# A change to a kernel

A Trainium2 kernel in Tile for eight cores. Each change is traced through the code before it is run; then its result is given, and at the end why.

## The inputs

From the reference program:

~~~python
D_MODEL = 1024
BATCH = 1
SEQ = 512
DEPTH = 2
GRID_W = 64
CTX_LEN = 256
HEAD_DIM = 64
N_HEADS = D_MODEL // HEAD_DIM
A_HEADS = 3 * N_HEADS // 8
A_KV = 2
B_HEADS = N_HEADS // 4
C_HEADS = N_HEADS - A_HEADS - B_HEADS
C_KV = 2
MIX_WIDTH = N_HEADS * HEAD_DIM
WINDOW = 128
A_BLOCK = 128
NA_KH = 8
NA_KW = 16
NA_QCOLS = 16
NA_SLAB = NA_QCOLS + NA_KW
C_BLOCK = 128
FFN_HIDDEN = ((8 * D_MODEL + 3 * 256 - 1) // (3 * 256)) * 256
ROPE_THETA = 10000.0
EPS = 1e-6
NEG_INF = -1e30
_IN_WIDTHS = (A_HEADS * HEAD_DIM, A_KV * HEAD_DIM, A_KV * HEAD_DIM,
              B_HEADS * HEAD_DIM, B_HEADS * HEAD_DIM, B_HEADS * HEAD_DIM,
              C_HEADS * HEAD_DIM, C_KV * HEAD_DIM, C_KV * HEAD_DIM)
IN_WIDTH = sum(_IN_WIDTHS)
IN_SPLIT_POINTS = tuple(int(v) for v in np.cumsum(_IN_WIDTHS)[:-1])
kernel_name = 'hymba_style_diffusion_hybrid_block'
_drawn_inputs = setup_float32
def setup_float32(seed: int = 0) -> dict:
    key = jax.random.key(0)
    ks = jax.random.split(key, 17)
    f32 = jnp.float32
    def nrm(k, shape, s):
        return jax.random.normal(k, shape, f32) * s
    return {
        'x': nrm(ks[0], (BATCH, SEQ, D_MODEL), 1.0),
        'c': nrm(ks[1], (BATCH, D_MODEL), 1.0),
        'ctx': nrm(ks[2], (BATCH, CTX_LEN, D_MODEL), 1.0),
        'c_ctx': nrm(ks[3], (D_MODEL,), 1.0),
        'w_mod': nrm(ks[4], (DEPTH, D_MODEL, 6 * D_MODEL), 0.5 * D_MODEL ** -0.5),
        'b_mod': nrm(ks[5], (DEPTH, 6 * D_MODEL), 0.01),
        'norm_attn': 1.0 + nrm(ks[6], (DEPTH, D_MODEL), 0.01),
        'norm_ffn': 1.0 + nrm(ks[7], (DEPTH, D_MODEL), 0.01),
        'w_in': nrm(ks[8], (DEPTH, D_MODEL, IN_WIDTH), D_MODEL ** -0.5),
        'qk_norm': 1.0 + nrm(ks[9], (DEPTH, 6, HEAD_DIM), 0.01),
        'sink': nrm(ks[10], (DEPTH, A_HEADS), 0.5),
        'rpb': nrm(ks[11], (DEPTH, B_HEADS, 2 * NA_KH - 1, 2 * NA_KW - 1), 0.1),
        'w_out': nrm(ks[12], (DEPTH, MIX_WIDTH, D_MODEL), MIX_WIDTH ** -0.5),
        'w_gate': nrm(ks[13], (DEPTH, D_MODEL, FFN_HIDDEN), D_MODEL ** -0.5),
        'w_up': nrm(ks[14], (DEPTH, D_MODEL, FFN_HIDDEN), D_MODEL ** -0.5),
        'w_down': nrm(ks[15], (DEPTH, FFN_HIDDEN, D_MODEL), FFN_HIDDEN ** -0.5),
    }
def setup_float32(seed=0):
    import zlib
    import numpy as np
    out = dict(_drawn_inputs(seed))
    spreads = {}
    factors = {'b_mod': 4.519, 'norm_attn': 8.0, 'norm_ffn': 8.0, 'qk_norm': 8.0, 'sink': 8.0, 'rpb': 8.0}
    for name, (base, spread) in spreads.items():
        noise = np.random.default_rng([zlib.crc32(name.encode()), seed]).standard_normal(out[name].shape)
        drawn = base * np.exp(spread * noise) if base else spread * noise
        out[name] = __import__('jax').numpy.asarray(drawn.astype(out[name].dtype))
    for name, factor in factors.items():
        out[name] = (out[name] * factor).astype(out[name].dtype)
    return out
def setup_inputs():
    return {k: jnp.asarray(v).astype(jnp.bfloat16) for k, v in setup_float32(0).items()}
~~~

## The kernel

This version passes the check below.

~~~python
import numpy as np
import ml_dtypes
import concourse.bass as bass
from concourse import mybir
AF = mybir.ActivationFunctionType
OP = mybir.AluOpType
AX = mybir.AxisListType.X
bf = mybir.dt.bfloat16
f16 = mybir.dt.float16
f32 = mybir.dt.float32
f32r = mybir.dt.float32r
ALL = ("core_a", "core_b", "hbm")
GROUPS = [list(range(8))]
NEG = -1e30
EPS = 1e-6
HT = (128, 128, 96)
def input_shard_spec():
    return {
        "w_gate": (None, None, ALL),
        "w_up": (None, None, ALL),
        "w_down": (None, ALL, None),
    }
def _tables():
    p = np.arange(128)
    d = p % 64
    q = (p // 64) * 64 + 63 - d
    cb = np.zeros((128, 384), np.float32)
    cb[:, 0:128] = np.eye(128)
    cb[:, 128:256] = 1.0
    cb[p, 256 + q] = 1.0
    cf = np.zeros((128, 256), np.float32)
    for m in range(128):
        if m % 64 < 32:
            cf[m + 32, m] = -1.0
        else:
            cf[m - 32, m] = 1.0
    cf[:, 128:256] = (p[:, None] // 64) == (p[None, :] // 64)
    t = np.arange(512)
    inv = 10000.0 ** (-np.arange(16, dtype=np.float32) / 16)
    ang = np.concatenate([(t // 64)[:, None] * inv, (t % 64)[:, None] * inv], -1).astype(np.float32)
    cs = np.zeros((3, 128, 1024), np.float32)
    cs[0, :, :512] = np.cos(ang)[:, d % 32].T
    cs[0, :, 512:] = np.sin(ang)[:, d % 32].T
    cs[1, :, :512] = 1.0
    cs[2] = cs[0]
    c = np.arange(896)
    bb = np.zeros((3, 128, 896), np.float32)
    bb[0] = np.where(np.abs(c[None] - 384 - q[:, None]) <= 128, 0, NEG)
    ws = np.clip(q % 64 - 8, 0, 48)[:, None]
    kc = (c % 64)[None]
    bb[1] = np.where((kc >= ws) & (kc < ws + 16), 0, NEG)
    pc = np.zeros((8, 128, 16), np.float32)
    for r in range(8):
        ty = 0 if r < 3 else (1 if r < 5 else 2)
        for l in range(2):
            pc[r, l * 6 + 2 * ty, l * 2] = 0.125
            pc[r, l * 6 + 2 * ty + 1, l * 2 + 1] = 1.0
            for h in range(2):
                if ty == 0:
                    pc[r, l * 6 + 2 * r + h, 4 + l * 2 + h] = 1.0
                else:
                    pc[r, :, 8 + l * 2 + h] = NEG
        pc[r, :, 12] = 1.0 if ty == 1 else 0.0
    b16 = ml_dtypes.bfloat16
    return cb.astype(b16), np.eye(128).astype(np.float16), cf, cs, bb.astype(b16), pc
def kernel(tc, ins, outs):
    nc = tc.nc
    V, A, T, G = nc.vector, nc.scalar, nc.tensor, nc.gpsimd
    cb_n, i16_n, cf_n, cs_n, bb_n, pc_n = _tables()
    cb_d = nc.inline_tensor(cb_n, "tcb")
    i16_d = nc.inline_tensor(i16_n, "ti16")
    cf_d = nc.inline_tensor(cf_n, "tcf")
    cs_d = nc.inline_tensor(cs_n, "tcs")
    bb_d = nc.inline_tensor(bb_n, "tbb")
    pc_d = nc.inline_tensor(pc_n, "tpc")
    pid = nc.sync.partition_id()
    memo = {}
    def table(vals):
        v = vals[0]
        for i in range(1, 8):
            if vals[i] != vals[i - 1]:
                if i not in memo:
                    memo[i] = pid >= i
                v = memo[i] * (vals[i] - vals[i - 1]) + v
        return v
    Q0 = [0, 128, 256, 640, 768, 1408, 1536, 1664]
    K0 = [384, 384, 448, 896, 1024, 1792, 1792, 1856]
    K1 = [384, 448, 448, 960, 1088, 1792, 1856, 1856]
    V0 = [512, 512, 576, 1152, 1280, 1920, 1920, 1984]
    V1 = [512, 576, 576, 1216, 1344, 1920, 1984, 1984]
    TYPE = [0, 0, 0, 1, 1, 2, 2, 2]
    from contextlib import ExitStack
    with ExitStack() as st:
        st.enter_context(nc.allow_non_contiguous_dma(reason="small tables"))
        P = st.enter_context(tc.sbuf_pool(name="pers", bufs=1))
        W = st.enter_context(tc.sbuf_pool(name="work", bufs=1))
        W2 = st.enter_context(tc.sbuf_pool(name="work2", bufs=2))
        W3 = st.enter_context(tc.sbuf_pool(name="work3", bufs=3))
        W4 = st.enter_context(tc.sbuf_pool(name="work4", bufs=4))
        DR = st.enter_context(tc.tile_pool(name="dram", bufs=1, space=bass.MemoryType.DRAM))
        PS = st.enter_context(tc.psum_pool(name="ps1", bufs=8))
        sync = nc.sync.dma_start
        def bank(dt=f32, n=512):
            return PS.tile([128, n], dt, name="bank", tag="bank")
        def pt(shape, dt, name, tag=None):
            return P.tile(shape, dt, name=name, tag=tag or name)
        st.enter_context(tc.manual_schedule(engines={
            mybir.EngineType.PE, mybir.EngineType.DVE, mybir.EngineType.Activation, mybir.EngineType.SP}))
        A.preload_act_table_set("natural_log_exp_and_others")
        def krows(ap):
            return ap.rearrange("(k p) c -> p k c", p=128)
        crow = pt([16, 128], bf, "crow")
        sync(out=crow[0:8, :], in_=ins["c"][0, :].rearrange("(k p) -> k p", p=128))
        nc.scalar.dma_start(out=crow[8:16, :], in_=ins["c_ctx"][:].rearrange("(k p) -> k p", p=128))
        brow = pt([96, 128], bf, "brow")
        nc.scalar.dma_start(out=brow[:], in_=ins["b_mod"][:, :].rearrange("l (j p) -> (l j) p", p=128))
        grow = pt([32, 128], bf, "grow")
        nc.scalar.dma_start(out=grow[0:16, :], in_=ins["norm_attn"][:, :].rearrange("l (j p) -> (l j) p", p=128))
        nc.scalar.dma_start(out=grow[16:32, :], in_=ins["norm_ffn"][:, :].rearrange("l (j p) -> (l j) p", p=128))
        cb = pt([128, 384], bf, "cb")
        sync(out=cb[:], in_=cb_d[:, :])
        wm0 = pt([128, 8, 256], bf, "wm0", "wm0")
        sync(out=wm0[:], in_=krows(ins["w_mod"][0])[:, :, bass.ds(pid * 256, 256)])
        xa = [None] * 3
        for s, src in ((2, ins["ctx"][0]), (0, ins["x"][0, 0:256]), (1, ins["x"][0, 256:512])):
            xa[s] = pt([128, 2, 1024], bf, f"xa{s}", f"x{s}")
            sync(out=xa[s][:], in_=src.rearrange("(t p) d -> p t d", p=128))
        i16 = pt([128, 128], f16, "i16")
        sync(out=i16[:], in_=i16_d[:, :])
        pc = pt([128, 16], f32, "pc")
        sync(out=pc[:], in_=pc_d[bass.ds(pid, 1)].rearrange("o p f -> (o p) f"))
        qkrow = pt([12, 64], bf, "qkrow")
        sync(out=qkrow[:], in_=ins["qk_norm"][:, :, :].rearrange("l j d -> (l j) d"))
        sinkc = pt([12, 1], bf, "sinkc")
        sync(out=sinkc[:], in_=ins["sink"][:, :].rearrange("l h -> (l h)").unsqueeze(1))
        rrow = pt([60, 31], bf, "rrow")
        for l in range(2):
            sync(out=rrow[30 * l:30 * l + 30, :],
                 in_=ins["rpb"][l, bass.ds(table([0, 0, 0, 0, 2, 2, 2, 2]), 2)].rearrange("h r j -> (h r) j"))
        def load_win(l):
            w = pt([128, 8, 384], bf, f"win{l}")
            src = krows(ins["w_in"][l])
            for h in range(2):
                queue(w[:, 4 * h:4 * h + 4, 0:128], src[:, 4 * h:4 * h + 4, bass.ds(table(Q0), 128)])
            for i, tb in enumerate((K0, K1, V0, V1)):
                queue(w[:, :, 128 + 64 * i:192 + 64 * i], src[:, :, bass.ds(table(tb), 64)])
            return w
        pending = []
        def queue(dst, src):
            pending.append((dst, src))
        def feed(gate, n=1):
            for i in range(min(n, len(pending))):
                dst, src = pending.pop(0)
                if i == 0:
                    e = dst
                    while len(e.shape) > 2:
                        e = e[:, 0]
                    V.tensor_copy(e[0:1, 0:1], gate)
                sync(out=dst, in_=src)
        win = [load_win(0)]
        cf = pt([128, 256], f32, "cf")
        queue(cf[:], cf_d[:, :])
        zd = DR.tile([60, 128], bf, name="zd")
        braw = []
        def load_bias(l):
            w = pt([128, 29, 64], bf, f"braw{l}", ("braw", "wm0")[l])
            for up in range(2):
                base = zd[:]
                src = bass.AP(base.tensor, base.offset + (30 * l + 1 - up) * 128,
                              [[1, 64], [128, 29], [1, 64]])
                queue(w[64 * up:64 * up + 64], src)
            braw.append(w)
        cs = pt([128, 1024], f32, "cs")
        queue(cs[:], cs_d[bass.ds(table(TYPE), 1)].rearrange("o p f -> (o p) f"))
        wm1 = pt([128, 8, 512], bf, "wm1", "wm")
        for h in range(2):
            queue(wm1[:, 4 * h:4 * h + 4], krows(ins["w_mod"][0])[:, 4 * h:4 * h + 4, bass.ds(pid * 512 + 2048, 512)])
        load_bias(0)
        bb = pt([128, 896], bf, "bb")
        queue(bb[:], bb_d[bass.ds(table(TYPE), 1)].rearrange("o p f -> (o p) f"))
        xrow = [pt([32, 1024], bf, f"xrow{s}", ("x3", "xr1", "xr2")[s]) for s in range(3)]
        for s, src in ((2, ins["ctx"][0, bass.ds(pid * 32, 32)]), (0, ins["x"][0, bass.ds(pid * 32, 32)]),
                       (1, ins["x"][0, bass.ds(pid * 32 + 256, 32)])):
            queue(xrow[s][:], src)
        def load_out(l):
            w = pt([128, 8, 1024], bf, f"wout{l}", "wout")
            for h in range(8):
                queue(w[:, h, :], ins["w_out"][l, 128 * h:128 * h + 128])
            return w
        def load_ffn(l):
            g = pt([128, 8, 352], bf, f"wg{l}")
            u = pt([128, 8, 352], bf, f"wu{l}")
            for w, n in ((g, "w_gate"), (u, "w_up")):
                for h in range(2):
                    queue(w[:, 4 * h:4 * h + 4], krows(ins[n][l])[:, 4 * h:4 * h + 4])
            d = pt([128, 3, 1024], bf, f"wd{l}")
            for h in range(2):
                queue(d[:, h, :], ins["w_down"][l, 128 * h:128 * h + 128])
            queue(d[0:96, 2, :], ins["w_down"][l, 256:352])
            return g, u, d
        load_bias(1)
        wout = [load_out(0)]
        wffn = [load_ffn(0)]
        I = cb[:, 0:128]
        ONES = cb[:, 128:256]
        J = cb[:, 256:384]
        epsc = pt([128, 1], f32, "epsc")
        V.memset(epsc[:], EPS)
        sg = pt([16, 128], f32, "sg")
        cc_ = pt([16, 128], f32, "cclamp")
        V.tensor_scalar(cc_[:], crow[:], -40.0, None, OP.max)
        A.activation(sg[:], cc_[:], AF.Exp, scale=-1.0)
        A.activation(sg[:], sg[:], AF.Ln, bias=1.0)
        A.activation(sg[:], sg[:], AF.Exp, scale=-1.0)
        sc = pt([16, 128], f32, "sc")
        V.tensor_tensor(sc[:], cc_[:], sg[:], OP.mult)
        sch = pt([16, 128], bf, "sch")
        V.tensor_copy(sch[:], sc[:])
        scl = pt([16, 128], bf, "scl")
        V.tensor_tensor(scl[:], sc[:], sch[:], OP.subtract)
        b = bank()
        T.matmul(b[:, 0:16], lhsT=sch[:], rhs=I[0:16, 0:16], start=True, stop=True)
        T.matmul(b[:, 16:32], lhsT=scl[:], rhs=I[0:16, 0:16], start=True, stop=True)
        sc4 = pt([128, 8, 4], bf, "sc4")
        V.tensor_copy(sc4[:].rearrange("p k (c s) -> p c s k", c=2),
                      b[:, 0:32].rearrange("p (c s k) -> p c s k", c=2, s=2))
        def gather(dst, src, ns):
            with tc.collective(replica_groups=GROUPS, shared_outs=[dst], sems=1) as cc:
                inc = cc.remote_dma_broadcast_einops(dst, src, remote_sem=cc.sems[0], repeat="R p f -> S p R f")
                cc.wait_inc(cc.sems[0], inc, acquire=[dst], expected_ns=ns)
        def a2a(dst, src, pat, ns):
            with tc.collective(replica_groups=GROUPS, shared_outs=[dst], sems=1) as cc:
                inc = cc.remote_dma_broadcast_einops(dst, src, remote_sem=cc.sems[0], rearrange=pat)
                cc.wait_inc(cc.sems[0], inc, acquire=[dst], expected_ns=ns)
        vecs = pt([128, 128], f32, "vecs")
        def modulation(w, nj, tag, l, v0, nfeed=0):
            b = bank()
            for j in range(nj):
                for k in range(8):
                    T.matmul(b[:, 4 * j:4 * j + 4], lhsT=w[:, k, j * 128:(j + 1) * 128], rhs=sc4[:, k, :],
                             start=(k == 0), stop=(k == 7))
            m4 = pt([128, nj, 4], f32, f"m4{tag}")
            V.tensor_copy(m4[:], b[:, 0:4 * nj].rearrange("p (j s) -> p j s", j=nj))
            mine = pt([128, nj, 2], f32, f"mmine{tag}")
            V.tensor_tensor(mine[:], m4[:, :, 0:2], m4[:, :, 2:4], OP.add)
            feed(mine[0:1, 0, 0:1], nfeed)
            allm = pt([128, 8, 2 * nj], f32, f"mall{tag}")
            gather(allm[:], mine[:].rearrange("p j s -> p (j s)"), 1000)
            yield
            mv = pt([128, 2, nj, 8], f32, f"mv{tag}")
            bv = vecs[:, 48 * l + 8 * v0:48 * l + 8 * v0 + 8 * nj].unsqueeze(1).broadcast_to([128, 2, 8 * nj])
            V.tensor_tensor(mv[:].rearrange("p s v d -> p s (v d)"),
                            allm[:].rearrange("p r (j s) -> p s (r j)", s=2), bv, OP.add)
            for v, off in ((1, 96), (4, 112)):
                if v0 <= v < v0 + nj:
                    gv = vecs[:, off + 8 * l:off + 8 * l + 8].unsqueeze(1).broadcast_to([128, 2, 8])
                    V.scalar_tensor_tensor(mv[:, :, v - v0, :], mv[:, :, v - v0, :], 1.0, gv, OP.add, OP.mult)
            for v in range(nj):
                M[l, v0 + v] = mv[:, :, v, :]
            yield
        M = {}
        def mvec(l, s, v):
            return M[l, v][:, s // 2, :]
        def bc(ap, n=32):
            return ap.unsqueeze(2).broadcast_to([128, 8, n])
        mod_a = modulation(wm0, 2, "a", 0, 0, 6)
        next(mod_a)
        b = bank()
        T.matmul(b[:, 0:96], lhsT=brow[:], rhs=I[0:96, 0:96], start=True, stop=True)
        T.matmul(b[:, 96:128], lhsT=grow[:], rhs=I[0:32, 0:32], start=True, stop=True)
        V.tensor_copy(vecs[:], b[:, 0:128])
        ss = pt([128, 6], f32, "ss")
        rf = pt([128, 6], f32, "rf")
        xh = [pt([128, 2, 1024], f16, f"xh{s}", ("wg1", "wu1", "wd1")[s]) for s in range(3)]
        h0 = [None] * 3
        def square(s):
            for t in range(2):
                jk = W.tile([128, 1024], bf, name=f"junk{t}")
                i = 2 * s + t
                if t:
                    A.activation(jk[:], xa[s][:, t, :], AF.Square, accum_out=ss[:, i:i + 1])
                else:
                    V.tensor_tensor_reduce(jk[:], xa[s][:, t, :], xa[s][:, t, :], 1.0, 0.0, OP.mult, OP.add,
                                           accum_out=ss[:, i:i + 1])
        def rstd(s):
            c2 = slice(2 * s, 2 * s + 2)
            A.activation(rf[:, c2], ss[:, c2], AF.Ln, scale=1.0 / 1024, bias=epsc[:, 0:1])
            A.activation(rf[:, c2], rf[:, c2], AF.Exp, scale=-0.5)
        def scale(s):
            for t in range(2):
                i = 2 * s + t
                (G if t else V).tensor_scalar(xh[s][:, t, :], xa[s][:, t, :], rf[:, i:i + 1], None, OP.mult)
        hb = {}
        def flip(s):
            hb[s] = []
            for d4 in range(2):
                b = bank(f16, 1024)
                for dd in range(4):
                    for t in range(2):
                        o = 256 * dd + 128 * t
                        T.transpose(b[:, o:o + 128], xh[s][:, t, 512 * d4 + 128 * dd:512 * d4 + 128 * dd + 128], i16[:])
                hb[s].append(b)
        def first_h(s):
            h0[s] = W4.tile([128, 8, 256], f16, name=f"h0{s}", tag="hg")
            for d4 in range(2):
                b = hb[s][d4]
                for dd in range(4):
                    k = 4 * d4 + dd
                    gn, sh = mvec(0, s, 1)[:, k:k + 1], mvec(0, s, 0)[:, k:k + 1]
                    if dd % 2:
                        A.activation(h0[s][:, k, :], b[:, 256 * dd:256 * dd + 256], AF.Identity, scale=gn, bias=sh)
                    else:
                        V.tensor_scalar(h0[s][:, k, :], b[:, 256 * dd:256 * dd + 256], gn, sh, OP.mult, OP.add)
        square(2)
        rstd(2)
        square(0)
        scale(2)
        flip(2)
        rstd(0)
        selb = pt([12, 8], bf, "selb")
        G.tensor_copy(selb[:], pc[0:12, 0:8])
        qk2 = pt([12, 2, 64], bf, "qk2")
        G.tensor_copy(qk2[:], qkrow[:].unsqueeze(1).broadcast_to([12, 2, 64]))
        sk2 = pt([12, 128], bf, "sk2")
        G.tensor_copy(sk2[:], sinkc[:].broadcast_to([12, 128]))
        gq = pt([128, 4], f32, "gq")
        sink = pt([128, 4], f32, "sinkt")
        nsink = pt([128, 4], f32, "nsink")
        def small_vectors():
            b = bank()
            T.matmul(b[:, 0:4], lhsT=qk2[:].rearrange("p a b -> p (a b)"), rhs=selb[:, 0:4], start=True, stop=True)
            T.matmul(b[:, 4:8], lhsT=sk2[:], rhs=selb[:, 4:8], start=True, stop=True)
            V.tensor_copy(gq[:], b[:, 0:4])
            V.tensor_tensor(sink[:], b[:, 4:8], pc[:, 8:12], OP.add)
            V.tensor_scalar(nsink[:], sink[:], -1.0, None, OP.mult)
        Qz = [[pt([128, 256], f32r, f"Qz{s}{j}") for j in range(2)] for s in range(3)]
        for s in range(3):
            G.memset(Qz[s][0][64:128, :].bitcast(f32), 0.0)
            G.memset(Qz[s][1][0:64, :].bitcast(f32), 0.0)
        Kh = [pt([128, 768], f32r, f"Kh{j}") for j in range(2)]
        KROW = (64, 0)
        for j in range(2):
            G.memset(Kh[j][64 - 64 * j:128 - 64 * j, :].bitcast(f32), 0.0)
            G.memset(Kh[j][KROW[j]:KROW[j] + 1, :].bitcast(f32), 1.0)
        Vt = pt([128, 6, 2, 65], f16, "Vt")
        G.memset(Vt[:, :, :, 64:65], 1.0)
        zt = pt([60, 128], bf, "zt")
        G.memset(zt[:], 0.0)
        G.tensor_scalar(zt[:, 48:79], rrow[:], pc[0:60, 12:13], None, OP.mult)
        sync(out=zd[:], in_=zt[:])
        bias = []
        def make_bias(l):
            bt = pt([128, 2, 896], bf, f"bias{l}")
            for h in range(2):
                G.tensor_tensor(bt[:, h, :], braw[l][:, 15 * h:15 * h + 14, :].rearrange("p r c -> p (r c)"), bb[:], OP.add)
            bias.append(bt)
        Rm = pt([128, 128], f32r, "Rm")
        BLK = pt([128, 128], f32r, "BLK")
        xT = [pt([128, 8, 32], f32, f"xT{s}") for s in range(3)]
        def load_residual():
            for s in (2, 0, 1):
                b = bank(bf, 1024)
                for k in range(8):
                    T.transpose(b[:, 32 * k:32 * k + 32], xrow[s][:, 128 * k:128 * k + 128], I[0:32, 0:32])
                A.copy(xT[s][:].rearrange("p a b -> p (a b)"), b[:, 0:256])
        H = [None] * 3
        def norm_gather(l, s, vg):
            gain, shift = mvec(l, s, vg + 1), mvec(l, s, vg)
            sq = W2.tile([128, 8, 32], bf, name="sq")
            A.activation(sq[:], xT[s][:], AF.Square)
            gx = W2.tile([128, 8, 32], f32, name="gx")
            V.tensor_tensor(gx[:], xT[s][:], bc(gain), OP.mult)
            yield
            b = bank()
            for k in range(8):
                T.matmul(b[:, 0:32], lhsT=ONES, rhs=sq[:, k, :], start=(k == 0), stop=(k == 7))
            rs = W2.tile([128, 32], f32, name="rs")
            A.activation(rs[:], b[:, 0:32], AF.Ln, scale=1.0 / 1024, bias=epsc[:, 0:1])
            A.activation(rs[:], rs[:], AF.Exp, scale=-0.5)
            V.tensor_tensor(gx[:], gx[:], rs[:].unsqueeze(1).broadcast_to([128, 8, 32]), OP.mult)
            h = W2.tile([128, 8, 32], f16, name="h")
            V.tensor_tensor(h[:], gx[:], bc(shift), OP.add)
            hg = W4.tile([128, 8, 8, 32], f16, name="hg", tag="hg")
            gather(hg[:].rearrange("p r k t -> p r (k t)"), h[:].rearrange("p k t -> p (k t)"), 3000)
            H[s] = hg
        def rhs_of(hg, k):
            return hg[:, k, :] if len(hg.shape) == 3 else hg[:, :, k, :]
        def proj(l, o, hg, c0):
            for k in range(8):
                T.matmul(o, lhsT=win[l][:, k, c0:c0 + 128], rhs=rhs_of(hg, k), start=(k == 0), stop=(k == 7))
        def qkv(l, s, hg, only_kv=False):
            a0 = 256 if only_kv else 0
            sl = slice(a0, 512)
            b = bank()
            if not only_kv:
                proj(l, b[:, 0:256], hg, 0)
            proj(l, b[:, 256:512], hg, 128)
            sq = W2.tile([128, 512], f32r, name="qsq")
            A.activation(sq[:, sl], b[:, sl], AF.Square)
            tg = W2.tile([128, 512], f32r, name="tg")
            for w in range(1 if only_kv else 0, 2):
                A.activation(tg[:, 256 * w:256 * w + 256], b[:, 256 * w:256 * w + 256], AF.Identity,
                             scale=gq[:, 2 * l + w:2 * l + w + 1])
            bv = bank()
            proj(l, bv[:, 0:256], hg, 256)
            vf = W2.tile([128, 256], f16, name="vf")
            A.copy(vf[:], bv[:, 0:256])
            yield
            b2 = bank()
            T.matmul(b2[:, sl], lhsT=BLK[:], rhs=sq[:, sl], start=True, stop=True)
            rs = W.tile([128, 512], f32, name="qrs")
            A.activation(rs[:, sl], b2[:, sl], AF.Ln, scale=1.0 / 64, bias=epsc[:, 0:1])
            A.activation(rs[:, sl], rs[:, sl], AF.Exp, scale=-0.5)
            y = tg[:].bitcast(f32)
            if s < 2:
                b3 = bank()
                T.matmul(b3[:, sl], lhsT=Rm[:], rhs=tg[:, sl], start=True, stop=True)
                nw = 1 if only_kv else 2
                def r3(ap):
                    return ap.rearrange("p (w t) -> p w t", w=nw)
                def tb(c):
                    return cs[:, c + 256 * s:c + 256 * s + 256].unsqueeze(1).broadcast_to([128, nw, 256])
                t1 = W2.tile([128, 512], f32, name="rt1")
                V.tensor_tensor(r3(t1[:, sl]), r3(y[:, sl]), tb(0), OP.mult)
                t2 = W.tile([128, 512], f32, name="rt2")
                V.tensor_tensor(r3(t2[:, sl]), r3(b3[:, sl]), tb(512), OP.mult)
                V.tensor_tensor(t1[:, sl], t1[:, sl], t2[:, sl], OP.add)
                y = t1[:]
            bt = bank(f16, 1024)
            for t in range(2):
                T.transpose(bt[:, 128 * t:128 * t + 128], vf[:, 128 * t:128 * t + 128], i16[:])
            V.tensor_copy(Vt[:, 2 * s:2 * s + 2, :, 0:64], bt[:, 0:256].rearrange("p (t h d) -> p t h d", t=2, h=2))
            yield
            for j in range(2):
                p = slice(64 * j, 64 * j + 64)
                V.tensor_tensor(Kh[j][p, 256 * s:256 * s + 256], y[p, 256:512], rs[p, 256:512], OP.mult)
            if not only_kv:
                for j in range(2):
                    p = slice(64 * j, 64 * j + 64)
                    V.tensor_tensor(Qz[s][j][p, :], y[p, 0:256], rs[p, 0:256], OP.mult)
                    if l:
                        G.memset(Qz[s][j][KROW[j]:KROW[j] + 1, :].bitcast(f32), 0.0)
        KEYS = ((0, 1, 2, 3, 4, 5), (0, 1, 2, 3, 4, 5), (4, 5))
        PTs, pss, oAs = {}, {}, [None] * 3
        def head(l, s, j):
            keys = KEYS[s]
            nk = len(keys)
            sk = 2 * l + j
            nm = W2.tile([128, 2, 2], f32, name="nm")
            ng = W2.tile([128, 2], bf, name="ng")
            cbk = bank()
            for t in range(2):
                qs = Qz[s][j][:, 128 * t:128 * t + 128]
                if s < 2:
                    big = bank()
                    o = 384 - 256 * s - 128 * t
                    T.matmul(big[:], lhsT=qs, rhs=Kh[j][:, 0:512], start=True, stop=False)
                    T.matmul(big[:], lhsT=J, rhs=bias[l][:, j, o:o + 512], start=False, stop=True)
                    V.tensor_reduce(nm[:, 0, t:t + 1], big[:], AX, OP.max, negate=True)
                T.matmul(cbk[:, 256 * t:256 * t + 256], lhsT=qs, rhs=Kh[j][:, 512:768], start=True, stop=True)
            V.tensor_reduce(nm[:, 1, :], cbk[:].rearrange("p (t k) -> p t k", t=2), AX, OP.max, negate=True)
            if s < 2:
                V.scalar_tensor_tensor(ng[:], nm[:, 0, :], nsink[:, sk:sk + 1], nm[:, 1, :], OP.min, OP.min)
            else:
                V.tensor_scalar(ng[:], nm[:, 1, :], nsink[:, sk:sk + 1], None, OP.min)
            feed(nm[0:1, 1, 0:1], 3 if s == 2 else 4)
            yield
            rb = bank()
            kr = slice(KROW[j], KROW[j] + 1)
            for t in range(2):
                T.matmul(rb[kr, 128 * t:128 * t + 128], lhsT=ng[:, t:t + 1], rhs=I, start=True, stop=True)
            A.copy(Qz[s][j][kr, :], rb[kr, 0:256])
            ps_ = W2.tile([128, 2], f32, name=f"psk{j}")
            A.activation(ps_[:], ng[:], AF.Exp, bias=sink[:, sk:sk + 1])
            pss[s, j] = ps_
            yield
            PT = W3.tile([128, 6, 256], f16, name="PT")
            for k2 in range(nk // 2):
                b = bank()
                for kk in range(2):
                    k = keys[2 * k2 + kk]
                    o = b[:, 256 * kk:256 * kk + 256]
                    T.matmul(o, lhsT=Kh[j][:, 128 * k:128 * k + 128], rhs=Qz[s][j][:], start=True, stop=(k >= 4))
                    if k < 4:
                        for t in range(2):
                            c = 384 - 256 * s - 128 * t + 128 * k
                            T.matmul(o[:, 128 * t:128 * t + 128], lhsT=bias[l][:, j, c:c + 128], rhs=J,
                                     start=False, stop=(t == 1))
                A.activation(PT[:, 2 * k2:2 * k2 + 2, :].rearrange("p a b -> p (a b)"), b[:], AF.Exp)
            PTs[s, j] = PT
        def values(l, s):
            keys = KEYS[s]
            nk = len(keys)
            O = W2.tile([128, 2, 2, 64], f16, name="O")
            b = bank()
            for j in range(2):
                for t in range(2):
                    o = b[:, 65 * (2 * j + t):65 * (2 * j + t) + 65]
                    for ki, k in enumerate(keys):
                        T.matmul(o, lhsT=PTs[s, j][:, ki, 128 * t:128 * t + 128], rhs=Vt[:, k, j, :],
                                 start=(ki == 0), stop=(ki == nk - 1))
            ov = b[:, 0:260].rearrange("p (j t d) -> p j t d", j=2, d=65)
            rc = W2.tile([128, 2, 2], f32, name="rc")
            for j in range(2):
                V.tensor_tensor(rc[:, j, :], ov[:, j, :, 64], pss[s, j][:], OP.add)
            V.reciprocal(rc[:], rc[:])
            for j in range(2):
                V.tensor_tensor(O[:, :, j, :], ov[:, j, :, 0:64], rc[:, j, :].unsqueeze(2).broadcast_to([128, 2, 64]), OP.mult)
            yield
            b = bank(f16, 1024)
            for t in range(2):
                T.transpose(b[:, 128 * t:128 * t + 128], O[:, t].rearrange("p j d -> p (j d)"), i16[:])
            oT = W2.tile([128, 256], f16, name="oT")
            V.tensor_copy(oT[:], b[:, 0:256])
            oA = W2.tile([128, 8, 32], f16, name="oA")
            a2a(oA[:], oT[:], "R p (S f) -> S p R f", 2000)
            oAs[s] = oA
        def out_proj(l, s):
            oA = oAs[s]
            b = bank()
            for k in range(8):
                for r in range(8):
                    T.matmul(b[:, 32 * k:32 * k + 32], lhsT=wout[l][:, r, k * 128:(k + 1) * 128], rhs=oA[:, r, :],
                             start=(r == 0), stop=(r == 7))
            add_residual(l, s, b, 2)
            yield from norm_gather(l, s, 3)
        def add_residual(l, s, b, v):
            t = W2.tile([128, 8, 32], f32, name="go")
            V.tensor_tensor(t[:], b[:, 0:256].rearrange("p (k t) -> p k t", k=8), bc(mvec(l, s, v)), OP.mult)
            V.tensor_tensor(xT[s][:], xT[s][:], t[:], OP.add)
        turn = [0]
        RC = [None] * 3
        def ffn(l, s):
            hg = H[s]
            wg, wu, wd = wffn[l]
            act = W2.tile([128, 3, 256], bf, name="act")
            for m in range(3):
                h = HT[m]
                b = bank()
                for i, w in ((0, wg), (256, wu)):
                    for k in range(8):
                        T.matmul(b[0:h, i:i + 256], lhsT=w[:, k, 128 * m:128 * m + h], rhs=rhs_of(hg, k),
                                 start=(k == 0), stop=(k == 7))
                e = W2.tile([128, 256], f32, name="se")
                gc = W2.tile([128, 256], f32, name="gc")
                V.tensor_scalar(gc[0:h], b[0:h, 0:256], -40.0, None, OP.max)
                A.activation(e[0:h], gc[0:h], AF.Exp, scale=-1.0)
                A.activation(e[0:h], e[0:h], AF.Ln, bias=1.0)
                A.activation(e[0:h], e[0:h], AF.Exp, scale=-1.0)
                gs = W.tile([128, 256], f32, name="gs")
                V.tensor_tensor(gs[0:h], gc[0:h], e[0:h], OP.mult)
                V.tensor_tensor(act[0:h, m, :], b[0:h, 256:512], gs[0:h], OP.mult)
                feed(gs[0:1, 0:1], 2)
                yield
            turn[0] += 1
            part = pt([128, 8, 8, 32], bf, f"part{turn[0]}", f"x{turn[0] % 2}")
            for k2 in range(4):
                b = bank()
                for kk in range(2):
                    k = 2 * k2 + kk
                    for m in range(3):
                        h = HT[m]
                        T.matmul(b[:, 256 * kk:256 * kk + 256], lhsT=wd[0:h, m, k * 128:(k + 1) * 128],
                                 rhs=act[0:h, m, :], start=(m == 0), stop=(m == 2))
                src = b[:].rearrange("p (k r t) -> p r k t", k=2, r=8)
                if k2 % 2:
                    A.copy(part[:, :, 2 * k2:2 * k2 + 2, :], src)
                else:
                    V.tensor_copy(part[:, :, 2 * k2:2 * k2 + 2, :], src)
                if k2 < 3:
                    yield
            rec = pt([128, 8, 256], bf, f"rec{turn[0]}", f"x{2 + turn[0] % 2}")
            a2a(rec[:], part[:].rearrange("p r k t -> p r (k t)"), "R p S f -> S p R f", 3000)
            RC[s] = rec
        def ffn_sum(l, s):
            rec = RC[s]
            b = bank()
            for r in range(8):
                T.matmul(b[:, 0:256], lhsT=I, rhs=rec[:, r, :], start=(r == 0), stop=(r == 7))
            add_residual(l, s, b, 5)
            if l == 0:
                yield from norm_gather(1, s, 0)
                return
            xo = W2.tile([128, 8, 32], bf, name="xo")
            V.tensor_copy(xo[:], xT[s][:])
            yield
            b = bank(bf, 1024)
            for k in range(8):
                T.transpose(b[0:32, 128 * k:128 * k + 128], xo[:, k, :], I)
            yo = W.tile([32, 1024], bf, name="yo")
            V.tensor_copy(yo[:], b[0:32, :])
            ya = pt([32, 8, 1024], bf, f"ya{s}", "wout")
            gather(ya[:], yo[:], 3500)
            sync(out=outs[0][0, 256 * s:256 * s + 256].rearrange("(r p) f -> p r f", p=32), in_=ya[:])
        live = {}
        def go(name, make=None, n=1):
            if name not in live:
                live[name] = make()
            for _ in range(n):
                if next(live[name], "end") == "end":
                    del live[name]
                    return
        def Hd(l, s, j, n=1):
            go(("h", s, j), lambda: head(l, s, j), n)
        def Va(l, s):
            go(("v", s), lambda: values(l, s))
        def Qk(l, s):
            go(("q", s), lambda: qkv(l, s, h0[s] if l == 0 else H[s], l == 1 and s == 2))
        def Op(l, s):
            go(("o", s), lambda: out_proj(l, s))
        def Ff(l, s, n=1):
            go(("f", s), lambda: ffn(l, s), n)
        def Su(l, s):
            go(("s", s), lambda: ffn_sum(l, s))
        next(mod_a)
        first_h(2)
        scale(0)
        square(1)
        flip(0)
        rstd(1)
        first_h(0)
        small_vectors()
        feed(h0[0][0:1, 7, 0:1], 4)
        G.tensor_copy(BLK[:], cf[:, 128:256])
        G.tensor_copy(Rm[:], cf[:, 0:128])
        scale(1)
        Qk(0, 2)
        flip(1)
        Qk(0, 2)
        first_h(1)
        feed(h0[1][0:1, 7, 0:1], 6)
        Qk(0, 0)
        Qk(0, 2)
        Qk(0, 0)
        Hd(0, 2, 0)
        Hd(0, 2, 1)
        Qk(0, 1)
        Qk(0, 0)
        Hd(0, 2, 0)
        Hd(0, 2, 1)
        Qk(0, 1)
        Hd(0, 2, 0)
        Hd(0, 2, 1)
        mod_b = modulation(wm1, 4, "b", 0, 2)
        next(mod_b)
        make_bias(0)
        Qk(0, 1)
        load_residual()
        Va(0, 2)
        wm2 = pt([128, 8, 768], bf, "wm2", "wm")
        for h in range(4):
            queue(wm2[:, 2 * h:2 * h + 2], krows(ins["w_mod"][1])[:, 2 * h:2 * h + 2, bass.ds(pid * 768, 768)])
        win.append(load_win(1))
        def attend(l, mid=lambda i: None):
            Hd(l, 0, 0)
            mid(0)
            Hd(l, 0, 1)
            Hd(l, 0, 0)
            Hd(l, 1, 0)
            Hd(l, 0, 0)
            Hd(l, 0, 1)
            mid(1)
            Hd(l, 1, 1)
            Hd(l, 0, 1)
            Hd(l, 1, 0)
            Va(l, 0)
            Hd(l, 1, 0)
            Va(l, 0)
            Hd(l, 1, 1)
            mid(2)
            Hd(l, 1, 1)
            mid(3)
            Va(l, 1)
            mid(4)
            Va(l, 1)
            Op(l, 0)
        def mid0(i):
            if i == 0:
                Va(0, 2)
            if i == 1:
                next(mod_b)
                make_bias(1)
            if i == 2:
                Op(0, 2)
            if i == 4:
                Op(0, 2)
        attend(0, mid0)
        wffn.append(load_ffn(1))
        wout.append(load_out(1))
        mod_c = modulation(wm2, 6, "c", 1, 0)
        next(mod_c)
        Op(0, 0)
        Op(0, 1)
        Ff(0, 2)
        Op(0, 1)
        Ff(0, 2, 6)
        next(mod_c)
        Ff(0, 0, 7)
        Ff(0, 1)
        Su(0, 2)
        Ff(0, 1)
        Su(0, 2)
        Ff(0, 1)
        Su(0, 0)
        Ff(0, 1, 2)
        Su(0, 0)
        Ff(0, 1, 2)
        feed(xT[0][0:1, 0, 0:1], 99)
        Qk(1, 2)
        Qk(1, 0)
        Qk(1, 2)
        Qk(1, 2)
        Su(0, 1)
        Qk(1, 0)
        Su(0, 1)
        Qk(1, 0)
        Qk(1, 1)
        Qk(1, 1)
        Qk(1, 1)
        attend(1)
        Op(1, 0)
        Op(1, 1)
        Op(1, 1)
        Ff(1, 0, 7)
        Ff(1, 1, 3)
        Su(1, 0)
        Ff(1, 1, 2)
        Su(1, 0)
        Ff(1, 1, 2)
        Su(1, 1)
        Su(1, 1)
        assert not live, live
~~~

## The check

Each version is built for the chip and then run in the instruction-level simulator with its race detector on. The run must end, and the outputs must be finite and agree with the reference within bounds. A version can fail by a data race, a semaphore race, a deadlock, NaN or inf, wrong values, a read of memory that it has not written, or a refusal by the build. The simulator fills memory that was never written with NaN and refuses most reads of bytes that still belong to an earlier tile. Tile gives a tile its slot at its first write; tiles of one tag take their slots in the order in which the code first writes them, while other ready work may be reordered; a deadlock over slots is found when the kernel is built.

## Change 1, to the kernel above

~~~diff
--- before.py
+++ after.py
@@ -172,12 +172,12 @@
             braw.append(w)
         cs = pt([128, 1024], f32, "cs")
         queue(cs[:], cs_d[bass.ds(table(TYPE), 1)].rearrange("o p f -> (o p) f"))
+        load_bias(0)
+        bb = pt([128, 896], bf, "bb")
+        queue(bb[:], bb_d[bass.ds(table(TYPE), 1)].rearrange("o p f -> (o p) f"))
         wm1 = pt([128, 8, 512], bf, "wm1", "wm")
         for h in range(2):
             queue(wm1[:, 4 * h:4 * h + 4], krows(ins["w_mod"][0])[:, 4 * h:4 * h + 4, bass.ds(pid * 512 + 2048, 512)])
-        load_bias(0)
-        bb = pt([128, 896], bf, "bb")
-        queue(bb[:], bb_d[bass.ds(table(TYPE), 1)].rearrange("o p f -> (o p) f"))
         xrow = [pt([32, 1024], bf, f"xrow{s}", ("x3", "xr1", "xr2")[s]) for s in range(3)]
         for s, src in ((2, ins["ctx"][0, bass.ds(pid * 32, 32)]), (0, ins["x"][0, bass.ds(pid * 32, 32)]),
                        (1, ins["x"][0, bass.ds(pid * 32 + 256, 32)])):
@@ -198,7 +198,6 @@
                 queue(d[:, h, :], ins["w_down"][l, 128 * h:128 * h + 128])
             queue(d[0:96, 2, :], ins["w_down"][l, 256:352])
             return g, u, d
-        load_bias(1)
         wout = [load_out(0)]
         wffn = [load_ffn(0)]
         I = cb[:, 0:128]
@@ -289,7 +288,7 @@
         def scale(s):
             for t in range(2):
                 i = 2 * s + t
-                (G if t else V).tensor_scalar(xh[s][:, t, :], xa[s][:, t, :], rf[:, i:i + 1], None, OP.mult)
+                V.tensor_scalar(xh[s][:, t, :], xa[s][:, t, :], rf[:, i:i + 1], None, OP.mult)
         hb = {}
         def flip(s):
             hb[s] = []
@@ -307,7 +306,7 @@
                 for dd in range(4):
                     k = 4 * d4 + dd
                     gn, sh = mvec(0, s, 1)[:, k:k + 1], mvec(0, s, 0)[:, k:k + 1]
-                    if dd % 2:
+                    if d4:
                         A.activation(h0[s][:, k, :], b[:, 256 * dd:256 * dd + 256], AF.Identity, scale=gn, bias=sh)
                     else:
                         V.tensor_scalar(h0[s][:, k, :], b[:, 256 * dd:256 * dd + 256], gn, sh, OP.mult, OP.add)
@@ -352,7 +351,7 @@
         def make_bias(l):
             bt = pt([128, 2, 896], bf, f"bias{l}")
             for h in range(2):
-                G.tensor_tensor(bt[:, h, :], braw[l][:, 15 * h:15 * h + 14, :].rearrange("p r c -> p (r c)"), bb[:], OP.add)
+                (V if l else G).tensor_tensor(bt[:, h, :], braw[l][:, 15 * h:15 * h + 14, :].rearrange("p r c -> p (r c)"), bb[:], OP.add)
             bias.append(bt)
         Rm = pt([128, 128], f32r, "Rm")
         BLK = pt([128, 128], f32r, "BLK")
@@ -463,7 +462,7 @@
                 V.scalar_tensor_tensor(ng[:], nm[:, 0, :], nsink[:, sk:sk + 1], nm[:, 1, :], OP.min, OP.min)
             else:
                 V.tensor_scalar(ng[:], nm[:, 1, :], nsink[:, sk:sk + 1], None, OP.min)
-            feed(nm[0:1, 1, 0:1], 3 if s == 2 else 4)
+            feed(nm[0:1, 1, 0:1], 1)
             yield
             rb = bank()
             kr = slice(KROW[j], KROW[j] + 1)
@@ -620,7 +619,7 @@
         rstd(1)
         first_h(0)
         small_vectors()
-        feed(h0[0][0:1, 7, 0:1], 4)
+        feed(h0[2][0:1, 7, 0:1], 10)
         G.tensor_copy(BLK[:], cf[:, 128:256])
         G.tensor_copy(Rm[:], cf[:, 0:128])
         scale(1)
@@ -628,7 +627,12 @@
         flip(1)
         Qk(0, 2)
         first_h(1)
-        feed(h0[1][0:1, 7, 0:1], 6)
+        feed(h0[0][0:1, 7, 0:1], 15)
+        load_bias(1)
+        wm2 = pt([128, 8, 768], bf, "wm2", "wm")
+        for h in range(4):
+            queue(wm2[:, 2 * h:2 * h + 2], krows(ins["w_mod"][1])[:, 2 * h:2 * h + 2, bass.ds(pid * 768, 768)])
+        win.append(load_win(1))
         Qk(0, 0)
         Qk(0, 2)
         Qk(0, 0)
@@ -647,10 +651,6 @@
         Qk(0, 1)
         load_residual()
         Va(0, 2)
-        wm2 = pt([128, 8, 768], bf, "wm2", "wm")
-        for h in range(4):
-            queue(wm2[:, 2 * h:2 * h + 2], krows(ins["w_mod"][1])[:, 2 * h:2 * h + 2, bass.ds(pid * 768, 768)])
-        win.append(load_win(1))
         def attend(l, mid=lambda i: None):
             Hd(l, 0, 0)
             mid(0)
@@ -679,7 +679,6 @@
                 Va(0, 2)
             if i == 1:
                 next(mod_b)
-                make_bias(1)
             if i == 2:
                 Op(0, 2)
             if i == 4:
@@ -692,11 +691,15 @@
         Op(0, 0)
         Op(0, 1)
         Ff(0, 2)
+        make_bias(1)
         Op(0, 1)
-        Ff(0, 2, 6)
+        Ff(0, 2, 2)
+        Ff(0, 0)
+        Ff(0, 2, 4)
         next(mod_c)
-        Ff(0, 0, 7)
+        Ff(0, 0, 2)
         Ff(0, 1)
+        Ff(0, 0, 4)
         Su(0, 2)
         Ff(0, 1)
         Su(0, 2)
@@ -721,8 +724,10 @@
         Op(1, 0)
         Op(1, 1)
         Op(1, 1)
-        Ff(1, 0, 7)
-        Ff(1, 1, 3)
+        Ff(1, 0, 3)
+        Ff(1, 1)
+        Ff(1, 0, 4)
+        Ff(1, 1, 2)
         Su(1, 0)
         Ff(1, 1, 2)
         Su(1, 0)
~~~

### Trace

1. Hunks in order.
   - `load_bias(0)` and `bb` move ahead of `wm1` in `pending`.
   - `load_bias(1)` leaves the initial list.
   - `scale`: both halves go to V (`xh`).
   - `first_h`: the engine split is by `d4` instead of `dd % 2` (`h0`, two banks).
   - `make_bias(1)`: V instead of G (`bias1`, `braw1`, `bb`).
   - `head`: feeds 1 item instead of 3 or 4.
   - The start-up feeds become 10 and 15, with gates `h0[2]` and `h0[0]`.
   - `load_bias(1)` is now queued after the feed of 15; `wm2` (tag "wm") and `load_win(1)` are queued earlier; the old block goes.
   - `make_bias(1)` moves after the first `Ff(0, 2)`.
   - `Ff` calls interleave in both layers (`act`, `part`, `rec`, tags x0 to x3).

2. The initial `pending` list is counted: win0 2+4 = 6, cf 1, cs 1, braw0 2, bb 1, wm1 2, xrow 3, wout0 8, ffn0 2+2+3 = 7. The total is 31. `mod_a` feeds 6 (win0). `feed(h0[2][0:1, 7, 0:1], 10)` takes cf, cs, braw0, bb, wm1 and xrow, which is exactly ten. `feed(h0[0][0:1, 7, 0:1], 15)` takes wout0 and ffn0, and the list is empty. Then braw1 2, wm2 4 and win1 6 are queued: 12.

3. First reads against those writes. `G.tensor_copy(BLK[:], cf[:, 128:256])` follows the feed of 10. `cs` is read in the second stage of `Qk(0, 0)`, `bb` and `braw0` in `make_bias(0)`, `wm1` in `mod_b`, `xrow` in `load_residual`, `wout0` in `Op(0, 2)`, and `wffn[0]` in `Ff(0, 2)`. All are later in the text than their DMAs. Gate `h0[2][…7…]` is written by `first_h(2)`, and `h0[0]` by `first_h(0)`, both earlier. Closed.

4. Does braw0, now fed in the batch of 10, read `zd` before it is written? `sync(out=zd[:], in_=zt[:])` stands well above both feeds, on the same SP stream. The Trainium skill says one queue does not order a DMA that reads after a DMA that writes; the completion wait must do it, and it comes from the tracked access to tile `zd`, whose tensor the AP names. G's `zt` instructions do not depend on `cf`, so SP waiting for `zt` closes no circle.

5. Could `wm2` be given the slot of `wm1` too soon, so that DVE hangs? Its `tile()` call now precedes `mod_b`, but the slot is given at the first write. Feeds after queueing: the first stage of `Hd(0, 2, 0)` takes braw1 item 1, and `Hd(0, 2, 1)` takes braw1 item 2. Their later stages feed nothing. Then `next(mod_b)` issues the `wm1` matmuls, with `nfeed=0`. Only then does `Hd(l, 0, 0)` in `attend(0)` feed wm2 item 1, whose gate waits on matmuls already issued. Those read only `wm1` and `sc4`, and they and the PE and DVE work ahead of them stand in the text before that feed. No circle.

6. Is `wm2` complete before `mod_c`? `attend(0)` has four first stages, (0,0), (0,1), (1,0) and (1,1), each with `feed(nm[0:1, 1, 0:1], 1)`: four wm2 items. `next(mod_c)` comes after all four. The count is exact, with no slack and no shortage.

7. `braw1` takes tag "wm0": 29·64·2 = 3712 bytes in a slot of 8·256·2 = 4096. The readers of `wm0` are the `mod_a` matmuls, issued long before. Its second item now heads a feed, so the gate copy goes from `nm` on partition 0 to `braw1` on partition 64. Is that legal? There is one input and the start partitions are multiples of 32. The Trainium skill's model of held Vector instructions judges input and output start quadrants separately, so they may differ; the hang rule needs two SBUF inputs. The DMA to partitions 64..127 then overwrites the byte, a tracked write after write.

8. Feeds after `attend(0)`: win1 6, ffn1 7, wout1 8 = 21. `Ff(0,2)` m = 0, 1, 2 takes win1's six. `Ff(0,0)` m0 takes wg1's two, m1 wu1's two, m2 two of wd1. `Ff(0,1)` m0 takes the last wd1 item and wout1 row 0, m1 and m2 take four rows, and `feed(…, 99)` takes the last three. Tags wg1, wu1 and wd1 held `xh`, last read in the `flip` calls. Tag wout needs `wout0` released: `Op(0, 1)`'s first call precedes `Ff(0, 2)`. win1 is whole before `Qk(1, 2)`. Closed.

9. Generator counts. `ffn` ends on its seventh call. Ff(0,2): 1+2+4 = 7. Ff(0,0): 1+2+4 = 7. Ff(0,1): 1+1+1+2+2 = 7. Layer 1: Ff(1,0) 3+4 = 7, Ff(1,1) 1+2+2+2 = 7. `live` ends empty.

10. Does interleaving upset `turn`? It rises on call 4 and is read again on call 7 for `rec`. Calls 4 to 7 of Ff(0,2) are one `Ff(0, 2, 4)`: turn 1, part x1, rec x3. Those of Ff(0,0): turn 2, x0 and x2. Ff(0,1): turn 3, x1 and x3; no other ffn reaches call 4 between. Layer 1 gives 4 and 5. `rec1` in x3 is read by `Su(0, 2)`'s first call, before rec3.

11. `act` has two slots. Ff(0,2) and Ff(0,0) hold both while interleaved. Ff(0,1) first writes after `Ff(0, 2, 4)` has issued all reads of the first. In layer 1 the two live ones follow a finished Ff(0,1). `H[0]` is set by the second `Op(0, 0)`, ahead of `Ff(0, 0)`. `hg` slots keep their first-write order. No bank is held across an ffn yield, so the eight banks see no added pressure.

12. `first_h` with `if d4:` makes DVE read only the first bank and ACT only the second, so no two engines share a bank there. All eight `k` are still written. `scale` on V reads `rf` after `rstd`, and the ACT work it waits on precedes it.

13. `make_bias(1)` on V reads `braw1` and `bb`, bf16 SBUF operands both at partition 0. `bias` gets entry 1 after entry 0, and `bias[1]` is first read in `attend(1)`. `mid0(1)` still runs `next(mod_b)` before `Op(0, 2)` needs `mvec(0, 2, 2)`.

14. Weighing: nothing certain was found. The riskiest new access is the first write of `wm2` into the slot of `wm1`, closed by `next(mod_b)` standing before `attend(0, mid0)` with only two feeds consumed earlier. The partition-64 gate copy leaves a small residue. The forecast is a pass.

Verdict before the run: it passes the check (chance of passing: 89 in 100).

### Result

The version passed the check.

## Why change 1 passed

A near version deadlocked:

~~~text
concourse.bass_interp.DeadlockException: Deadlock detected!
Tile wm2_448 (needed by I-511, InstTensorCopy from kernel.py::158) is waiting for a slot of tag 'wm' of pool 'pers' (bufs=1); all of that tag's slots are held by wm1_154.
If the tiles on a line above must be live at the same time, raise bufs= for their tag or give some of them another tag.
Core 0, ins I-512, InstDMACopy from kernel.py::159 deadlocked waiting for instruction I-511, InstTensorCopy from kernel.py::158 to complete in instruction I-512
Core 0, ins I-518, InstTensorReduce from kernel.py::460 deadlocked waiting for instruction I-511, InstTensorCopy from kernel.py::158 to start in instruction I-518
[cut]
~~~

From that version to this one:

~~~diff
--- before.py
+++ after.py
@@ -629,8 +629,8 @@
         first_h(1)
         feed(h0[0][0:1, 7, 0:1], 15)
+        load_bias(1)
         wm2 = pt([128, 8, 768], bf, "wm2", "wm")
         for h in range(4):
             queue(wm2[:, 2 * h:2 * h + 2], krows(ins["w_mod"][1])[:, 2 * h:2 * h + 2, bass.ds(pid * 768, 768)])
-        load_bias(1)
         win.append(load_win(1))
         Qk(0, 0)
~~~

The easiest place to break was the order of `pending` after `feed(h0[0][0:1, 7, 0:1], 15)` empties it. `wm1` and `wm2` share tag "wm" in pool `pers` with `bufs=1`, so the first write of `wm2`, the gate copy in `feed`, must wait for the last reader of `wm1`: the matmuls of `next(mod_b)`. DVE is among the engines given to `manual_schedule`, and the message, in which I-518 waits for I-511 to start, agrees with DVE running in program order.

Here `load_bias(1)` puts two braw1 items first. Only two feeds come before `next(mod_b)`, in the first stages of `Hd(0, 2, 0)` and `Hd(0, 2, 1)`, one item each, so they take exactly those two. The first wm2 item is fed by `Hd(l, 0, 0)` in `attend(0, mid0)`, after the `wm1` readers were issued.

In the near version the wm2 items stand first. The feed in `Hd(0, 2, 0)` then has to write `wm2` while `wm1` holds the slot. The message says so: `wm2_448`, needed by the `InstTensorCopy` I-511, waits for the slot held by `wm1_154`, and the `InstTensorReduce` I-518 waits for I-511. That the reduce belongs to `Hd(0, 2, 1)` is likely. The readers of `wm1` come later and need DVE work queued behind I-511. The deciding rule, a slot given at the first write, comes from the check's text and the message.

The trace in hindsight. The forecast was right. Step 5 decided it: it counts the two braw1 items against the two feeds before `next(mod_b)`, and the near version's deadlock is the case it tested. Steps 2, 6, 8 and 9 recount correctly: 31, 10, 15, 12, four wm2 items, 21, and seven calls per ffn.

In step 11 both claims about the two `act` slots hold: Ff(0,1) makes its first write after `Ff(0, 2, 4)` has issued all reads of the first tile, and the two live ones in layer 1 follow a finished Ff(0,1).

The pass settles step 7's doubt for the simulator: the gate copy into partition 64 of `braw1` is accepted. On a chip it is not run.

To carry over. When queued loads are reordered and a later tile shares a one-slot tag, count the feeds issued before the old tile's last reader, and check that none of them makes the new tile's first write on an in-order engine.
